# A change to a kernel

A Trainium2 kernel in raw Bass. Each change is traced through the code before it is run; then its result is given, and at the end why.

## The inputs

From the reference program:

~~~python
D_MODEL = 2048
BATCH = 1
SEQ = 512
DEPTH = 1
DEC_BATCH = 8
DEC_SEQ = 8
PAST_LEN = 512
PAGE_SIZE = 128
H_RET = 8
DK_RET = 128
DV_RET = 256
RET_CHUNK = 128
H_SB = 8
D_SB = 128
SB_BLOCK = 128
SB_BIAS_INIT = -8.0
ROPE_BASE = 10000.0
EPS_RMS = 1e-6
EPS_GN = 1e-5
W_RET_QK = H_RET * DK_RET
W_RET_V = H_RET * DV_RET
W_SB = H_SB * D_SB
SPLITS = (W_RET_QK, W_RET_QK, W_RET_V, W_RET_V, W_SB, W_SB, W_SB, W_SB, D_MODEL, D_MODEL)
IN_COLS = 2 * W_RET_QK + 2 * W_RET_V + 4 * W_SB + 2 * D_MODEL
kernel_name = 'retention_stickbreaking_gated_hybrid_step'
_drawn_inputs = setup_inputs
def setup_inputs(seed: int = 0) -> dict:
    key = jax.random.key(seed)
    ks = jax.random.split(key, 14)
    n_pages = PAST_LEN // PAGE_SIZE
    n_used = DEC_BATCH * n_pages
    n_pool = n_used + n_used // 4
    f32 = jnp.float32
    x_prompt = jax.random.normal(ks[0], (BATCH, SEQ, D_MODEL), f32)
    x_sample = jax.random.normal(ks[1], (DEC_BATCH, DEC_SEQ, D_MODEL), f32)
    state_ret = 0.5 * jax.random.normal(ks[2], (DEPTH, DEC_BATCH, H_RET, DK_RET, DV_RET), f32)
    cache_sb_k = jax.random.normal(ks[3], (DEPTH, n_pool, PAGE_SIZE, H_SB, D_SB), f32)
    cache_sb_v = jax.random.normal(ks[4], (DEPTH, n_pool, PAGE_SIZE, H_SB, D_SB), f32)
    page_table = jax.random.permutation(ks[5], n_pool)[:n_used].reshape(DEC_BATCH, n_pages).astype(jnp.int32)
    norm_gain = 1.0 + 0.01 * jax.random.normal(ks[6], (DEPTH, D_MODEL), f32)
    w_in = jax.random.normal(ks[7], (DEPTH, D_MODEL, IN_COLS), f32) * D_MODEL ** -0.5
    sb_bias = SB_BIAS_INIT + 0.1 * jax.random.normal(ks[13], (DEPTH, H_SB), f32)
    ret_gn_gain = 1.0 + 0.01 * jax.random.normal(ks[8], (DEPTH, W_RET_V), f32)
    w_ret_proj = jax.random.normal(ks[9], (DEPTH, W_RET_V, D_MODEL), f32) * W_RET_V ** -0.5
    w_sb_proj = jax.random.normal(ks[10], (DEPTH, W_SB, D_MODEL), f32) * W_SB ** -0.5
    w_out = jax.random.normal(ks[11], (DEPTH, D_MODEL, D_MODEL), f32) * D_MODEL ** -0.5
    final_norm_gain = 1.0 + 0.01 * jax.random.normal(ks[12], (D_MODEL,), f32)
    return {'x_prompt': x_prompt, 'x_sample': x_sample, 'state_ret': state_ret,
            'cache_sb_k': cache_sb_k, 'cache_sb_v': cache_sb_v, 'page_table': page_table,
            'norm_gain': norm_gain, 'w_in': w_in, 'sb_bias': sb_bias, 'ret_gn_gain': ret_gn_gain,
            'w_ret_proj': w_ret_proj, 'w_sb_proj': w_sb_proj, 'w_out': w_out,
            'final_norm_gain': final_norm_gain}
def setup_inputs(seed=0):
    import zlib
    import numpy as np
    out = dict(_drawn_inputs(seed))
    spreads = {}
    factors = {'cache_sb_k': 8.0,
     'cache_sb_v': 8.0,
     'norm_gain': 3.785,
     'sb_bias': 8.0,
     'ret_gn_gain': 8.0,
     'w_sb_proj': 8.0,
     'final_norm_gain': 5.807}
    for name, (base, spread) in spreads.items():
        noise = np.random.default_rng([zlib.crc32(name.encode()), seed]).standard_normal(out[name].shape)
        drawn = base * np.exp(spread * noise) if base else spread * noise
        out[name] = __import__('jax').numpy.asarray(drawn.astype(out[name].dtype))
    for name, factor in factors.items():
        out[name] = (out[name] * factor).astype(out[name].dtype)
    return out
~~~

## The kernel

This version passes the check below. Parts that the changes do not touch are left out, as marked.

~~~python
from contextlib import ExitStack
import numpy as np
import concourse.bass as bass
from concourse import mybir
F32 = mybir.dt.float32
F32R = mybir.dt.float32r
I32 = mybir.dt.int32
ALU = mybir.AluOpType
ACT = mybir.ActivationFunctionType
P = 128
D_MODEL = 2048
SEQ = 512
NB, TS = 8, 8
NS = NB * TS
T = SEQ + NS
# ... lines 16 to 18 left out
DV = 256
PAGES = 4
KT = D_MODEL // P
QK = 4
# ... lines 23 to 30 left out
ZS0, ZN0, ZW = 1280, 1536, 1600
# ... lines 32 to 38 left out
    return out | {"acc_act0": act0, "acc_act1": act1, "acc_dve0": dve0, "acc_dve1": dve1,
                  "acc_read0": act0 + dve0, "acc_read1": act1 + dve1} | more
PER_SB = {k: 2 * v for k, v in _PAIR.items()} | dict(
    z_act0=6, z_act1=1, z_act2=1, z_act3=5, z_dve1=5, z_dve2=5, z_dve3=4, z_read0=6, z_read1=6, z_read2=6, z_read3=9,
    qs=1, zq_ready=2, o_ev=1, lh_done=4, ll_done=3, w_ln=4, l_raw=3, l_ready=3, x_raw=3, x_ready=3, a_ready=4,
    kn=2, vn=2, s_masked=2, ls_low=1, k_out=32, v_out=32, br=1, b_out=16, gate_raw=1, ln_made=1, sig_made=1,
# ... lines 45 to 51 stand in the diff
class Tally:
    def __init__(self, eng, sems):
        self.eng, self.sems, self.n, self.loop = eng, sems, {}, None
    def value(self, name):
        n = self.n.get(name, 0)
        if self.loop is None:
            return n
        i, first, each, _ = self.loop
        return i * each.get(name, 0) + (n - first * each.get(name, 0))
    def take(self, name, k=1):
        self.n[name] = self.n.get(name, 0) + k
        self.eng.wait_ge(self.sems[name], self.value(name))
    def room(self, name, k=1):
        v = self.value(name)
        if not (isinstance(v, int) and v <= 0):
            self.eng.wait_ge(self.sems[name], v)
        self.n[name] = self.n.get(name, 0) + k
# ... lines 69 to 78 left out
    def enter(self, i, first, each):
        self.loop = (i, first, each, dict(self.n))
    def leave(self, turns):
        _, _, each, before = self.loop
        for name, n in self.n.items():
            one = n - before.get(name, 0)
            assert one == (each.get(name, 0) if one else 0), (name, one, each.get(name, 0))
            self.n[name] = before.get(name, 0) + one * turns
        self.loop = None
def build(nc, x_prompt, x_sample, state_ret, cache_k, cache_v, page_table, norm_gain, w_in, sb_bias, gn_gain,
# ... lines 89 to 91 left out
    with ctx:
# ... lines 93 to 96 left out
        S = {n: ctx.enter_context(nc.semaphore(n)) for n in names}
# ... lines 98 to 105 left out
        XH, _ = sb("XH", [P, KT, T], F32R)
        XL, _ = sb("XL", [P, KT, T], F32R)
        t_at = top[0]
        TH, tl_at = sb("TH", [P, 3, 8, HALF], F32R)
        TL, _ = sb("TL", [P, 3, 8, HALF], F32R)
        raw_at = top[0]
        RAW, _ = sb("RAW", [P, 5, 8, P])
        HI, _ = sb("HI", [P, 3, 8, P], F32R)
        LO, _ = sb("LO", [P, 3, 8, P], F32R)
        IDENT, _ = sb("IDENT", [P, P])
        SBB, _ = sb("SBB", [P, H])
        BIAS, _ = sb("BIAS", [P, 1])
        PT, _ = sb("PT", [1, NB * PAGES], I32)
        SSQ, _ = sb("SSQ", [P, 8])
        RSTD, _ = sb("RSTD", [P, 8])
        ws = top[0]
        XN, _ = sb("XN", [P, 5, D_MODEL], at=t_at)
        JUNK, _ = sb("JUNK", [P, D_MODEL], at=raw_at + 2 * 4096)
        QK_, at = sb("QK_", [P, 2, T], at=ws)
        VG, at = sb("VG", [P, 2, T], at=at)
        KN, _ = sb("KN", [P, 5, P], at=at)
        GS_T, _ = sb("GS_T", [P, 2, T], at=at)
        LH, at = sb("LH", [P, ZS0], F32R, at=at)
        NGB, _ = sb("NGB", [P, D_MODEL], at=at)
        RLR, _ = sb("RLR", [P, 8, T], at=at)
        RLB, _ = sb("RLB", [P, 8, T], F32R, at=at)
        KV, at = sb("KV", [P, NB, 4 * P], at=at)
        UO, _ = sb("UO", [P, 2, P], at=at)
        OV, _ = sb("OV", [P, 2, P], at=at)
        ZQ, at = sb("ZQ", [P, 4 * P], at=at)
        RHB, _ = sb("RHB", [P, 8, T], F32R, at=at)
        T1R, _ = sb("T1R", [P, 8, HALF], at=at)
        NGR, _ = sb("NGR", [1, D_MODEL], at=at)
        ZZ, at = sb("ZZ", [P, ZW + 24], at=at)
        LO_, _ = sb("LO_", [P, ZS0], F32R, at=at)
        LL, at = sb("LL", [P, ZW], at=at)
        VN, at = sb("VN", [P, 5, P], at=at)
        QS, at = sb("QS", [P, NS + 24], at=at)
        MATSR, at = sb("MATSR", [P, 2, P], F32R, at=at)
        GG, at = sb("GG", [P, T], at=at)
        KEEP, at = sb("KEEP", [P, 2, NS], at=at)
# ... lines 147 to 149 left out
        TLR, _ = sb("TLR", [P, 3, 8, HALF], at=tl_at)
# ... lines 151 to 155 left out
        RTT, _ = sb("RTT", [P, 2, T], at=at)
# ... lines 157 to 162 left out
        RVT, _ = sb("RVT", [P, 2, T], at=at)
# ... lines 164 to 168 left out
        KD, _ = sb("KD", [P, 4, P], at=at)
        VREP, _ = sb("VREP", [P, 2, 2, 4, 4, TS], at=at)
        VHI, _ = sb("VHI", [P, 2, DV], F32R, at=at + 2048)
        VALL, _ = sb("VALL", [P, 2, DV], at=at + 4096)
# ... lines 173 to 175 left out
        KREP, _ = sb("KREP", [P, 2, 4, 4, TS], at=at)
        KOP, at = sb("KOP", [P, 2, P], F32R, at=at)
        VOP, at = sb("VOP", [P, 2, DV], F32R, at=at)
# ... lines 179 to 202 left out
        GT, _ = sb("GT", [P, 2, T], at=t_at + 50688)
# ... lines 204 to 207 left out
        Z = [ctx.enter_context(nc.psum_tensor(f"Z{s}", [P, 512], F32)) for s in range(4)]
        def acc(s):
            return ACC[s][:, :, 0:HALF]
        def one(ap):
            return ap.rearrange("p (o n) -> p o n", o=1)
# ... lines 213 to 218 left out
        def x_part(kh, th, low=False):
# ... lines 220 to 227 left out
        def _(sp):
            t = Tally(sp, S)
            rot = [0]
            def weights(w, col, half):
                s = rot[0] % 2
                rot[0] += 1
                t.room(f"raw_free{s}")
                src = w[half * 1024:(half + 1) * 1024, bass.ds(col, P)].rearrange("(k p) n -> p k n", p=P)
                sp.dma_start(RAW[:, s], src).then_inc(S[f"raw_in{s}"], 16)
# ... lines 237 to 283 left out
            def pair(w, c1, c2):
                upper_blocks(w, c1, c2)
                lower_blocks(w, c1, c2)
# ... lines 287 to 467 left out
            weights(w_ret[0], 0, 0)
            t.past("lo_made", 6)
            weights(w_ret[0], 0, 1)
            t.skip("lo_made", 7)
            gates_out(d_gr, 12, RQK, 0)
# ... lines 473 to 496 stand in the diff
            block_of(w_out[0], P, 0, 3, "a21_in")
            couple(6)
            block_of(w_out[0], P, 1, 4, "a22_early")
            couple(7)
            def residual(c):
# ... lines 502 to 515 left out
            for k in range(1, 8):
                upper_blocks(w_out[0], 2 * k * P, (2 * k + 1) * P)
                if k == 1:
                    sp.wait_ge(S["lows_made"], 23)
                    sp.wait_ge(S["mg_used"], KT)
# ... lines 521 to 543 left out
        def _(pe):
# ... lines 545 to 605 left out
            for g in range(4):
                t.room(f"z_read{g}")
                pe.matmul(Z[g][:, :], VN[0:1, 0, :], NGR[0:1, g * 512:(g + 1) * 512], start=True, stop=True)\
                    .then_inc(S[f"z_dve{g}"], 1)
# ... lines 610 to 613 left out
            OPER = [(x_part(0, 0), x_part(0, 0, True)), (TH[:, 0], TL[:, 0]), (TH[:, 1], TL[:, 1]),
# ... lines 615 to 644 left out
            def pair(after, oper=OPER, hook=None):
                for n in range(7):
                    product(n, oper, hook)
                    after(n)
                t.skip("hi_made", 7)
                t.skip("lo_made", 7)
                t.skip("comb", 7)
                t.skip("p1_copied")
# ... lines 653 to 683 left out
            def sb_attention(q):
# ... lines 685 to 701 left out
                if q == 1:
# ... lines 703 to 707 left out
                    mm.then_inc(S["z_dve2"], 1)
                    t.room("z_read3")
                    t.settle()
                    transpose(Z[3][0:NS, P:2 * P], VG[:, 0, SEQ:T]).then_inc(S["z_dve3"], 1)
# ... lines 712 to 714 left out
                if q == 4:
# ... lines 716 to 719 left out
                    suffix(0, 0, [1, 2, 3]).then_inc(S["z_dve2"], 1)
                    group_back()
                if q == 5:
                    t.room("z_read2")
                    suffix(1, 0, [2, 3]).then_inc(S["z_dve2"], 1)
                if q == 6:
                    t.room("z_read2")
                    suffix(2, 0, [3])
                    suffix(3, 256, []).then_inc(S["z_dve2"], 1)
# ... lines 729 to 732 left out
                if q == 9:
                    t.take("a_ready", 3)
                    t.take("vn", 2)
                    t.room("z_read2")
                    for j, (o, n) in enumerate(BLK):
                        mm = pe.matmul(Z[2][:, SEQ - n:SEQ], VN[:, j, :], ZZ[:, o:o + n], start=j == 0, stop=j == 3)
                    mm.then_inc(S["z_dve2"], 1)
                if q == 9:
# ... lines 741 to 758 stand in the diff
                    t.room("z_read3")
                    for g in range(2):
                        for c in range(PAGES + 1):
                            for j in range(4):
                                b = 4 * g + j
                                if c == 0:
                                    t.take(f"v_in{b}", 64)
                                a0 = (ZS0 + c * NS if c < PAGES else ZN0) + b * TS
                                mm = pe.matmul(Z[3][32 * j:32 * j + 32, g * P:(g + 1) * P], ZZ[:, a0:a0 + 32],
                                               KV[:, b, c * P:(c + 1) * P] if c < PAGES else VN[:, 4, :],
                                               start=c == 0, stop=c == PAGES)
                    mm.then_inc(S["z_dve3"], 1)
                if q == 12:
                    t.take("o_ev")
                    t.room("z_read3")
                    for g in range(2):
                        mm = transpose(Z[3][:, g * P:(g + 1) * P], OV[:, g, :])
                    mm.then_inc(S["z_dve3"], 1)
            def new_keys():
# ... lines 778 to 780 left out
                mm.then_inc(S["z_act0"], 1)
                t.room("z_read1")
                t.settle()
                transpose(Z[1][0:NS, 0:P], QK_[:, 1, SEQ:T]).then_inc(S["z_dve1"], 1)
            def sb_head(first, new):
                for u in range(2):
                    def after(n):
# ... lines 788 to 796 left out
            def nothing(n):
# ... lines 798 to 825 left out
            def chunk_outputs(g):
# ... lines 827 to 836 left out
                mm.then_inc(S[f"z_dve{g}"], 1)
            def sample_rows(g):
                t.take("st_in0", 32)
                t.take("st_in1", 32)
                if g == 0:
                    t.take("km")
                    t.room("z_read3")
                out = Z[3][:, g * DV:(g + 1) * DV]
                for m in range(2):
                    pe.matmul(out, POP[:, m, g, :, :].rearrange("p b n -> p (b n)"), VOP[:, m, :], start=m == 0, stop=False)
                for j in range(4):
                    b = 4 * g + j
                    mm = pe.matmul(out[32 * j:32 * j + 32, :], QM[:, b * TS:b * TS + 32], ST[:, j // 2, j % 2, :],
# ... lines 850 to 861 stand in the diff
                t.room(f"z_read{g}")
                for c in range(4):
                    mm = transpose(Z[g][:, c * P:(c + 1) * P], ON[:, c, g * P:(g + 1) * P])
                mm.then_inc(S[f"z_dve{g}"], 1)
            def ret_attention(n):
                if n in (1, 2):
# ... lines 868 to 875 stand in the diff
                    t.take("on", 2)
                    t.room("z_read3")
                    t.settle()
                    for q in range(4):
                        mm = transpose(Z[3][:, q * P:(q + 1) * P], ON[:, 4 + q // 2, q % 2 * P:(q % 2 + 1) * P])
                    mm.then_inc(S["z_dve3"], 1)
            def values_by_token():
                t.past("comb", 0)
                for g, z in ((0, 2), (1, 1)):
                    t.room(f"z_read{z}")
# ... lines 886 to 888 left out
            def sample_values():
# ... lines 890 to 895 left out
                mm.then_inc(S["z_act0"], 1)
            def query_key():
# ... lines 898 to 902 left out
                mm.then_inc(S["z_dve0"], 1)
# ... lines 904 to 906 left out
                mm.then_inc(S["z_act1"], 1)
# ... lines 908 to 916 left out
                mm.then_inc(S["z_dve3"], 1)
            def chunk_states():
                t.take("kd")
                t.take("rvn", 2)
                for z, cc in ((1, (0, 1)), (2, (2, 3))):
# ... lines 922 to 925 left out
                    mm.then_inc(S[f"z_dve{z}"], 1)
# ... lines 927 to 935 left out
            def head(attend):
                for u in range(3):
                    def after(n):
# ... lines 939 to 969 left out
            def back(k, src):
# ... lines 971 to 974 left out
                mm.then_inc(S[f"z_dve{k}"], 1)
                t.room(f"z_read{2 + k}")
                t.settle()
                transpose(Z[2 + k][0:NS, 0:P], src[:, k, SEQ:T]).then_inc(S[f"z_dve{2 + k}"], 1)
# ... lines 979 to 991 left out
            for p in range(1, 7):
                def after(n):
# ... lines 994 to 1037 left out
        def _(act):
# ... lines 1039 to 1077 left out
            def hi(n, first=False, pos=None):
# ... lines 1079 to 1092 left out
                act.activation(HI[:, SLOT[pos]], RAW[:, SRC[n]], ACT.Copy).then_inc(S["hi_made"], 1)
            def pair(dst, ready, after, first=False, made=0):
                for n in range(7):
                    if n >= made:
                        hi(n, first)
                    if n == 3:
                        ready()
                        t.past("prod", 1)
                        act.activation(dst[:, 0, 0:HALF], BANK[0], ACT.Copy).then_inc(S["p1_copied"], 1)
                    after(n)
                t.skip("prod", 7)
                t.skip("sum_made", 4)
                t.skip("comb", 7)
# ... lines 1106 to 1120 left out
            def evacuate(s, dst):
                t.take(f"acc_act{s}")
                act.activation(two(dst), acc(s), ACT.Copy).then_inc(S["h0_ev"], 1)
                act.drain().then_inc(S[f"acc_read{s}"], 1)
            def softplus(lo, hi_, parts):
# ... lines 1126 to 1129 left out
                act.activation(LL[:, lo:hi_], LL[:, lo:hi_], ACT.Ln, bias=1.0).then_inc(S["w_ln"], parts)
            def even_keys(b):
                t.take("z_act0")
                act.activation(KV[:, b, :], Z[0][:, :], ACT.Copy).then_inc(S["z_read0"], 1)
            def query_logits(copy):
                t.take("z_act3")
                act.activation(ZQ[:, :], Z[3][:, :], ACT.Copy).then_inc(S["zq_ready"], 1)
                act.drain().then_inc(S["z_read3"], 1)
            def logits_back(g):
# ... lines 1139 to 1143 left out
                act.drain().then_inc(S["z_read3"], 1)
            def weights_of(j):
                o, n = SEG[j]
                t.take("x_ready")
                act.activation(ZZ[:, o:o + n], ZZ[:, o:o + n], ACT.Exp).then_inc(S["a_ready"], 1)
            def sb_attention(n, a):
                if n == 2:
                    act.activation(BIAS[:, 0:1], SBB[:, bass.ds(a, 1)], ACT.Copy)
                    act.drain()
                    for g, (o, m) in enumerate(SEG):
                        t.take(f"z_act{g}")
                        act.activation(ZZ[:, o:o + m], Z[g][:, 0:m], ACT.Identity, scale=SCALE, bias=BIAS[:, 0:1])
                        act.drain().then_inc(S[f"z_read{g}"], 1)
# ... lines 1157 to 1159 left out
                    act.activation(QS[:, 0:NS], QK_[:, 0, SEQ:T], ACT.Copy).then_inc(S["qs"], 1)
                    act.drain().then_inc(S["z_read3"], 1)
# ... lines 1162 to 1164 left out
                if n == 4:
                    even_keys(2)
                    t.take("k_out", 32)
                    for o, m in SEG:
                        t.take("l_ready")
                        act.activation(LH[:, o:o + m], LL[:, o:o + m], ACT.Copy).then_inc(S["lh_done"], 1)
                if n == 5:
                    query_logits(0)
                    t.past("comb", 0)
                    t.room("b_out", 16)
# ... lines 1175 to 1182 left out
                if n == 7:
                    even_keys(6)
                    weights_of(0)
                if n == 8:
                    query_logits(1)
                    weights_of(1)
# ... lines 1189 to 1198 stand in the diff
                    act.activation(ZZ[0:NS, ZN0:ZW], ZZ[0:NS, ZN0:ZW], ACT.Exp).then_inc(S["a_ready"], 1)
            def new_keys():
                t.take("z_act0")
                act.activation(KN[:, 0:4, :], Z[0][:, :].rearrange("p (n d) -> p n d", n=4), ACT.Copy)\
                    .then_inc(S["kn"], 1)
                act.drain().then_inc(S["z_read0"], 1)
            def x_high(to, raw, k):
                act.wait_ge(S["t_raw"], k)
# ... lines 1207 to 1215 stand in the diff
                        sb_attention(7 * u + n, a)
                        if new and 7 * u + n == 10:
# ... lines 1218 to 1224 stand in the diff
                if q == 7:
                    x_high(TH[:, 1], TLR[:, 1], 2)
                    evacuate(1, QK_[:, 1, :])
                if q == 8:
                    x_high(TH[:, 0], TLR[:, 0], 3)
                if q == 10:
# ... lines 1231 to 1253 left out
            def branch_high(k):
                act.activation(RHB[:, k:k + 2, :], RLR[:, k:k + 2, :], ACT.Copy).then_inc(S["rh_done"], 1)
# ... lines 1256 to 1272 left out
            for k in range(16):
# ... lines 1274 to 1285 left out
                act.activation(two(MO[:, s, :]), acc(s), ACT.Copy).then_inc(S["m_ready"], 1)
                act.drain().then_inc(S[f"acc_read{s}"], 1)
            def rstd(lo, hi_):
# ... lines 1289 to 1294 left out
                for c in range(lo, hi_):
                    act.activation(NM5[:, c:c + 1], NM5[:, c:c + 1], ACT.Copy, scale=RS5[:, c:c + 1])
                act.drain()
            def apply_norm(lo, hi_, g):
                rstd(lo, hi_)
                for c in range(lo, hi_):
                    act.activation(ON[:, c, :], Z[g][:, (c - lo) * DV:(c - lo + 1) * DV], ACT.Identity,
                                   scale=RS5[:, c:c + 1], bias=NM5[:, c:c + 1]).then_inc(S["on"], 1)
                act.drain().then_inc(S[f"z_read{g}"], 1)
            def ret_attention(n, a):
                if n == 4:
                    apply_norm(0, 2, 0)
                if n == 5:
                    apply_norm(2, 4, 1)
                if n == 13:
                    apply_norm(4, 6, 3)
# ... lines 1311 to 1323 stand in the diff
                        rows = RVT[:, g, SEQ:T].rearrange("p (b m c n) -> p m b c n", b=4, m=2, c=1)
                        for m in range(2):
                            act.activation(VREP[:, g, m, :, :, :], rows[:, m].broadcast_to([P, 4, 4, TS]), ACT.Copy)
                    rows = RQK[:, 1, SEQ:T].rearrange("p (b m c n) -> p m b c n", b=4, m=2, c=1)
                    for m in range(2):
                        ins = act.activation(KREP[:, m, :, :, :], rows[:, m].broadcast_to([P, 4, 4, TS]), ACT.Copy)
                    ins.then_inc(S["swapped"], 1)
                if n == 17:
                    for g, z in ((0, 2), (1, 1)):
                        t.take(f"z_act{z}")
                        act.activation(RVN[:, 0:4, g * P:(g + 1) * P], Z[z][:, :].rearrange("p (n d) -> p n d", n=4),
                                       ACT.Copy).then_inc(S["rvn"], 1)
                        act.drain().then_inc(S[f"z_read{z}"], 1)
# ... lines 1337 to 1340 left out
                    act.activation(VALL[:, :, :], rows, ACT.Copy, scale=TAB[:, T_MV:T_MV + 1]).then_inc(S["ks_made"], 1)
                    act.drain().then_inc(S["z_read0"], 1)
                if n == 19:
# ... lines 1344 to 1346 left out
                    act.drain().then_inc(S["z_read1"], 1)
            def head(a):
                for u, dst in enumerate((RQK, RVT, RG)):
# ... lines 1350 to 1358 left out
                    def after(n):
# ... lines 1360 to 1369 left out
            for k in range(3, 8):
# ... lines 1371 to 1377 left out
                def after(n):
# ... lines 1379 to 1386 left out
            for u in range(8):
# ... lines 1388 to 1396 left out
                def after(n):
# ... lines 1398 to 1404 left out
            def r_high(k):
                act.activation(XH[:, k:k + 2, :], RRAW[:, k:k + 2, :], ACT.Copy).then_inc(S["rh_done"], 1)
# ... lines 1407 to 1476 left out
            for p in range(7):
                def after(n):
# ... lines 1479 to 1504 left out
        def _(dve):
            t = Tally(dve, S)
            splits = [0]
            def split():
# ... lines 1509 to 1512 left out
                part = slice(s % 2 * QK, (s % 2 + 1) * QK)
# ... lines 1514 to 1522 left out
            def scale_half(a):
                dve.wait_ge(S["rs0"], 1)
                part = slice(a * 1024, (a + 1) * 1024)
# ... lines 1526 to 1555 left out
            def finish(dst):
# ... lines 1557 to 1559 left out
                dve.tensor_tensor(dst[:, 0, HALF:T], dst[:, 0, HALF:T], BANK[3], ALU.add).then_inc(S["comb"], 1)
                dve.drain()
            def sums(early=False):
# ... lines 1563 to 1573 left out
                dve.tensor_tensor(RAW[:, 2], RAW[:, 4], RAW[:, 2], ALU.add).then_inc(S["sum_made"], 1)
            def pair(dst, last, after, made=0):
                if made == 0:
                    lo(0)
                    sums()
                if last is not None:
                    finish(last)
                after(0)
                if made < 3:
                    lo(1)
                after(1)
                if made < 3:
                    lo(2)
                t.take("a12_in", 16)
                dve.tensor_tensor(RAW[:, 4], RAW[:, 1], RAW[:, 4], ALU.subtract).then_inc(S["sum_made"], 1)
                after(2)
                if made < 4:
                    lo(3)
                t.take("p1_copied")
                t.past("prod", 2)
                dve.tensor_tensor(dst[:, 0, HALF:T], dst[:, 0, 0:HALF], BANK[1], ALU.add).then_inc(S["comb"], 1)
                dve.drain()
                after(3)
                lo(4)
                t.past("prod", 3)
                dve.tensor_tensor(dst[:, 1, 0:HALF], dst[:, 0, HALF:T], BANK[2], ALU.add).then_inc(S["comb"], 1)
                dve.drain()
                after(4)
                lo(5)
                t.past("prod", 4)
                dve.tensor_tensor(dst[:, 1, HALF:T], dst[:, 1, 0:HALF], BANK[3], ALU.add).then_inc(S["comb"], 1)
                dve.tensor_tensor(dst[:, 0, HALF:T], dst[:, 0, HALF:T], BANK[3], ALU.add).then_inc(S["comb"], 1)
                after(5)
                lo(6)
                t.past("prod", 5)
                dve.tensor_tensor(dst[:, 0, 0:HALF], dst[:, 0, 0:HALF], BANK[0], ALU.add).then_inc(S["comb"], 1)
                after(6)
                t.skip("hi_made", 7)
                t.skip("prod", 7)
# ... lines 1613 to 1626 left out
            def x_low(to, raw, high):
                t.take("rh_done")
                dve.tensor_tensor(to, raw, high.bitcast(F32), ALU.subtract).then_inc(S["lows_made"], 1)
            def odd_keys(b):
                t.take("z_dve1")
                dve.tensor_copy(KV[:, b, :], Z[1][:, :]).then_inc(S["z_read1"], 1)
# ... lines 1633 to 1636 left out
            def low(dst, src, hi):
                t.take("rh_done")
                dve.tensor_tensor(dst, src, hi.bitcast(F32), ALU.subtract)
            def less_later(j):
                o, n = SEG[j]
                t.take("z_dve2")
                dve.tensor_tensor(ZZ[:, o:o + n], ZZ[:, o:o + n], Z[2][:, 0:n], ALU.subtract).then_inc(S["x_raw"], 1)
                dve.drain().then_inc(S["z_read2"], 1)
            def new_values():
# ... lines 1646 to 1648 left out
                dve.drain().then_inc(S["z_read2"], 1)
                t.take("z_dve3")
                dve.tensor_copy(VN[0:NS, 4, :], Z[3][0:NS, P:2 * P]).then_inc(S["vn"], 1)
                dve.drain().then_inc(S["z_read3"], 1)
            def new_keys():
                t.take("z_dve1")
                dve.tensor_copy(KN[0:NS, 4, :], Z[1][0:NS, 0:P]).then_inc(S["kn"], 1)
                dve.drain().then_inc(S["z_read1"], 1)
            def sb_attention(n):
# ... lines 1658 to 1668 left out
                    less_later(1)
                if n == 7:
                    t.take("ln_made")
                    dve.scalar_tensor_tensor(GG[:, :], VG[:, 1, :], 0.0, GG[:, :], ALU.min, ALU.subtract)\
                        .then_inc(S["gate_raw"], 1)
                if n == 8:
# ... lines 1675 to 1695 stand in the diff
                    t.take("z_dve2")
                    dve.tensor_tensor(GG[:, 0:SEQ], Z[2][:, :], GG[:, 0:SEQ], ALU.mult)
                    dve.drain().then_inc(S["z_read2"], 1)
                if n == 12:
                    t.take("z_dve3")
                    dve.tensor_copy(OV[:, :, :], Z[3][:, 0:256].rearrange("p (g d) -> p g d", g=2))\
                        .then_inc(S["o_ev"], 1)
                    dve.drain().then_inc(S["z_read3"], 1)
                if n == 13:
                    t.take("z_dve3")
                    by_sample = "p (b t) -> p b t"
                    dve.tensor_tensor(GG[:, SEQ:T].rearrange(by_sample, b=NB),
                                      Z[3][:, 0:256].rearrange("p (b s) -> p b s", b=NB)[:, :, 0:TS],
                                      GG[:, SEQ:T].rearrange(by_sample, b=NB), ALU.mult).then_inc(S["br"], 1)
                    dve.drain().then_inc(S["z_read3"], 1)
            def sb_head(new, first=False):
                for u, dst in enumerate((QK_, VG)):
                    def after(n):
# ... lines 1714 to 1751 left out
            dve.memset(ZZ[:, ZN0:ZW + 24], 0.0).then_inc(S["zz_set"], 1)
# ... lines 1753 to 1792 left out
            def prompt_states():
# ... lines 1794 to 1798 left out
                dve.drain().then_inc(S["z_read1"], 1)
                t.take("z_dve2")
                dve.scalar_tensor_tensor(SP_[:, 2, :], SP_[:, 1, :], TAB[:, T_GC:T_GC + 1], Z[2][:, 0:DV],
                                         ALU.mult, ALU.add)
                dve.drain()
                dve.scalar_tensor_tensor(SP_[:, 3, :], SP_[:, 2, :], TAB[:, T_GC:T_GC + 1], Z[2][:, DV:2 * DV],
                                         ALU.mult, ALU.add).then_inc(S["s_ready"], 1)
                dve.drain().then_inc(S["z_read2"], 1)
            def normalise(lo_, hi_, zb):
                for c in range(lo_, hi_):
                    dve.bn_stats(STAT[:, c, :], zb[:, (c - lo_) * DV:(c - lo_ + 1) * DV])
                dve.drain()
                for c in range(lo_, hi_):
                    ins = dve.bn_aggr(MV[:, c, :], STAT[:, c, :])
# ... lines 1813 to 1823 stand in the diff
                t.take(f"z_dve{g}")
                dve.tensor_tensor(RT[:, g, 0:SEQ], Z[g][:, :], RG[:, g, 0:SEQ], ALU.mult)
                dve.drain().then_inc(S[f"z_read{g}"], 1)
            def gated_samples():
                t.take("z_dve3")
                for g in range(2):
# ... lines 1830 to 1833 left out
                    ins = dve.tensor_tensor(RT[:, g, SEQ:T].rearrange(groups, k=4, t=TS), by_token,
                                            RG[:, g, SEQ:T].rearrange(groups, k=4, t=TS), ALU.mult)
                ins.then_inc(S["r_ready"], 1)
                dve.drain().then_inc(S["z_read3"], 1)
            def ret_attention(n):
                if n == 0:
                    prompt_states()
                if n == 3:
                    t.take("z_dve0")
                    normalise(0, 2, Z[0])
# ... lines 1844 to 1860 stand in the diff
                if n == 20:
                    t.take("r_out", 16)
            def rotary(part):
                if part == 0:
                    t.take("swapped")
                    t.skip("swapped")
                    dve.tensor_tensor(RTT[:, :, :], RTT[:, :, :], one(RCS[:, 1, :]).broadcast_to([P, 2, T]), ALU.mult)
                if part == 1:
                    dve.tensor_tensor(RQK[:, :, :], RQK[:, :, :], one(RCS[:, 0, :]).broadcast_to([P, 2, T]), ALU.mult)
                    dve.drain()
                if part == 2:
                    dve.tensor_tensor(RQK[:, :, :], RQK[:, :, :], RTT[:, :, :], ALU.add).then_inc(S["rot"], 1)
            def ret_new(n):
                if n in (10, 11, 12):
                    rotary(n - 10)
                if n == 19:
# ... lines 1877 to 1881 left out
                    dve.drain().then_inc(S["z_read0"], 1)
# ... lines 1883 to 1888 left out
                    dve.drain().then_inc(S["z_read3"], 1)
# ... lines 1890 to 1903 left out
            def head(a):
                for u, dst in enumerate((RQK, RVT, RG)):
                    def after(n):
# ... lines 1907 to 1914 left out
            for k in range(3, 8):
                def after(n):
# ... lines 1917 to 1928 left out
            for u in range(8):
                def after(n):
# ... lines 1931 to 1964 left out
            def operand(j, i):
                if j == 2:
                    ins = dve.tensor_tensor(raw(2, i), quarter_of(0, 1), quarter_of(0, 0), ALU.subtract)
                if j == 0:
                    ins = dve.tensor_tensor(raw(0, i), quarter_of(1, 1), raw(2, i), ALU.subtract)
                if j == 1:
                    ins = dve.tensor_tensor(raw(1, i), quarter_of(1, 1), quarter_of(0, 1), ALU.subtract)
                if j == 3:
                    ins = dve.tensor_tensor(raw(3, i), quarter_of(1, 0), raw(0, i), ALU.subtract)
                ins.then_inc(S["t_made"], 1)
# ... lines 1975 to 2035 left out
            def add(c, s):
# ... lines 2037 to 2045 left out
            def weigh(k, lo_, hi_):
# ... lines 2047 to 2051 left out
                ins = dve.tensor_tensor(cols, cols, one(F2[:, k % 2, :]).broadcast_to([P, m - lo_, 2 * P]), ALU.mult)
                if hi_ == 5:
                    cols = HH[0:NS, 4, 2 * k * P:2 * (k + 1) * P]
                    ins = dve.tensor_tensor(cols, cols, F2[0:NS, k % 2, :], ALU.mult)
# ... lines 2056 to 2058 left out
            for p in range(7):
                def after(n):
# ... lines 2061 to 2130 left out
        def _(pool):
# ... lines 2132 to 2136 left out
            def mask(buf, fill, raw, ready, g):
                t.take(raw)
                t.settle()
                for o in ((0,), (512,), (896, 1152))[g]:
                    ins = causal(buf, o, fill)
# ... lines 2142 to 2205 left out
        to, at = np.arange(32) // TS, np.arange(32) % TS
# ... lines 2207 to 2235 left out
~~~

## The check

Each version is built for the chip and then run in the instruction-level simulator with its race detector on. The run must end, and the outputs must be finite and agree with the reference within bounds. A version can fail by a data race, a semaphore race, a deadlock, NaN or inf, wrong values, a read of memory that it has not written, or a refusal by the build. The simulator fills memory that was never written with NaN and refuses most reads of bytes that still belong to an earlier tile.

## Change 1, to the kernel above

~~~diff
--- before.py
+++ after.py
@@ -45,7 +45,7 @@
     **{f"k_in{b}": 64 for b in range(8)}, **{f"v_in{b}": 64 for b in range(8)})
 PER_PSB = per(4, act0=2, act1=2, m_ready=4, m_out0=32, m_out1=32)
 PER_RET = {k: 3 * v for k, v in _PAIR.items()} | dict(
-    z_act0=1, z_dve0=3, z_dve1=3, z_act1=2, z_dve2=5, z_act2=1, z_dve3=3, z_read0=4, z_read1=5, z_read2=6, z_read3=3, stat=3,
+    z_act0=1, z_dve0=5, z_dve1=3, z_act1=2, z_dve2=3, z_act2=1, z_dve3=3, z_read0=6, z_read1=5, z_read2=4, z_read3=3, stat=3,
     on=6, kd=1, qd=1, p_ready=1, km=1, s_ready=1, st_in0=64, st_in1=64, st_new=4, st_out0=64, st_out1=64, r_ready=1, r_out=16,
     rvn=2, rot=1, tab_in=16, tab_used=1, gain_in=16, gain_used=1, s_out=16, gate_raw=1, ln_made=1, sig_made=1, ks_made=1, swapped=2)
 PER_C = per(4, dve0=1, dve1=1, mg_in0=48, mg_in1=48, mg_used=2, t_ready=2, rh_done=2, merged=2, t_made=4)
@@ -473,24 +473,31 @@
             def merge_in(c, s):
                 for k, src in enumerate((d_gr, d_gs, d_m)):
                     sp.dma_start(MGI[:, s, k, :], src[c]).then_inc(S[f"mg_in{s}"], 16)
+            def merges(i):
+                for k in range(2):
+                    t.take("mg_used")
+                    merge_in(i + 8 * k, k)
             weights(w_ret[0], 8 * P, 0)
             sp.wait_ge(S["g_out0"], 16 * 8)
             merge_in(0, 0)
             weights(w_ret[0], 8 * P, 1)
+            weights(w_ret[0], P, 0)
             gates_out(d_gr, 14, RG, 1)
             sp.wait_ge(S["g_out1"], 16 * 8)
             merge_in(8, 1)
+            weights(w_ret[0], P, 1)
+            weights(w_ret[0], 9 * P, 0)
+            weights(w_ret[0], 9 * P, 1)
+            merges(1)
             def couple(i):
                 for k in range(2):
                     weights(w_ret[0], (i + 8 * k) * P, 0)
                     weights(w_ret[0], (i + 8 * k) * P, 1)
-                for k in range(2):
-                    t.take("mg_used")
-                    merge_in(i + 8 * k, k)
-            with sp.Fori(1, 4) as i:
-                t.enter(i, 1, PER_C)
+                merges(i)
+            with sp.Fori(2, 4) as i:
+                t.enter(i, 2, PER_C)
                 couple(i)
-                t.leave(3)
+                t.leave(2)
             couple(4)
             block_of(w_out[0], 0, 0, 2, "a11_in")
             couple(5)
@@ -741,18 +748,9 @@
                     t.take("ls_low")
                     t.skip("lh_done")
                     t.room("z_read3")
-                    for low in range(2):
-                        part = LO_[:, low * 320:(low + 1) * 320]
-                        pe.matmul(Z[3][:, 0:256], MATSR[:, 0, :], part[:, 0:256], start=low == 0, stop=False)
-                        for c in (3, 2, 1):
-                            pe.matmul(Z[3][:, 0:c * NS].rearrange("p (o n) -> p o n", o=c), MATSR[:, 1, :],
-                                      one(part[:, c * NS:(c + 1) * NS]).broadcast_to([P, c, NS]), start=False, stop=False)
-                        pe.matmul(Z[3][:, 0:256].rearrange("p (o n) -> p o n", o=4), MATSR[0:NS, 1, :],
-                                  one(part[0:NS, 256:320]).broadcast_to([NS, 4, NS]), start=False, stop=low == 1)
-                    for low in range(2):
-                        part = LO_[:, low * 320:(low + 1) * 320]
-                        mm = pe.matmul(Z[3][0:NS, 256:256 + NS], MATSR[0:NS, 0, 0:NS], part[0:NS, 256:320],
-                                       start=low == 0, stop=low == 1)
+                    for m, part in ((0, 0), (1, 0), (1, 512), (0, 512)):
+                        mm = pe.matmul(Z[3][:, 64 * m:320], MATSR[:, m, :], LO_[:, part + 192 * (1 - m):part + 512 - 256 * m],
+                                       start=m == 0 and part == 0, stop=m == 0 and part == 512)
                     mm.then_inc(S["z_dve3"], 1)
                 if q == 11:
                     t.take("a_ready")
@@ -850,12 +848,15 @@
                                    start=False, stop=True)
                 if g == 1:
                     mm.then_inc(S["z_dve3"], 1)
-            def sample_states(j):
+            def sample_states(g):
                 t.room("z_read2")
+                t.room("z_read0")
                 for k in range(2):
-                    mm = pe.matmul(Z[2][:, k * DV:(k + 1) * DV], KOP[32 * j:32 * j + 32, k, :],
-                                   VOP[32 * j:32 * j + 32, k, :], start=True, stop=True)
-                mm.then_inc(S["z_dve2"], 1)
+                    for j, z in ((2 * g, 2), (2 * g + 1, 0)):
+                        mm = pe.matmul(Z[z][:, k * DV:(k + 1) * DV], KOP[32 * j:32 * j + 32, k, :],
+                                       VOP[32 * j:32 * j + 32, k, :], start=True, stop=True)
+                        if k == 1:
+                            mm.then_inc(S[f"z_dve{z}"], 1)
             def normed_back(g):
                 if g == 0:
                     t.take("on", 4)
@@ -868,8 +869,8 @@
                     chunk_outputs(n - 1)
                 if n in (2, 10):
                     sample_rows(n // 10)
-                if n in (2, 4, 10, 11):
-                    sample_states({2: 0, 4: 1, 10: 2, 11: 3}[n])
+                if n in (4, 10):
+                    sample_states(n // 10)
                 if n in (6, 7):
                     normed_back(n - 6)
                 if n == 15:
@@ -1189,10 +1190,12 @@
                     t.take("gate_raw")
                     act.activation(GG[:, :], GG[:, :], ACT.Exp).then_inc(S["sig_made"], 1)
                 if n == 9:
-                    weights_of(2)
                     logits_back(1)
                     act.drain()
                     softplus(ZS0, ZW, 1)
+                    weights_of(2)
+                    t.take("s_masked")
+                    act.activation(LO_[:, 512:1024], LL[:, 0:512], ACT.Copy).then_inc(S["lh_done"], 1)
                 if n == 11:
                     t.take("s_masked")
                     act.activation(ZZ[:, ZS0:ZN0], ZZ[:, ZS0:ZN0], ACT.Exp)
@@ -1207,9 +1210,6 @@
                 act.activation(to, raw, ACT.Copy).then_inc(S["rh_done"], 1)
             def nothing():
                 pass
-            def sample_high():
-                t.take("s_masked")
-                act.activation(LO_[:, 0:320], LL[:, ZS0:ZW], ACT.Copy).then_inc(S["lh_done"], 1)
             def sb_head(a, new, first=False):
                 for u, dst in enumerate((QK_, VG)):
                     def after(n):
@@ -1218,7 +1218,7 @@
                             new_keys()
                         if not new and u == 1:
                             gate_parts(n, QK_, GS_T, QK_)
-                    pair(dst, (nothing, sample_high)[u], after, first and u == 0, 1 if first and u == 0 else 0)
+                    pair(dst, nothing, after, first and u == 0, 1 if first and u == 0 else 0)
             for q in range(16):
                 if q == 3:
                     evacuate(0, QK_[:, 0, :])
@@ -1311,13 +1311,13 @@
                 if n == 18:
                     act.dma_start(d_r[bass.ds(2 * a, 2)].rearrange("c p n -> p c n"), RT[:, :, :]).then_inc(S["r_out"], 16)
             def ret_new(n):
-                if n == 8:
+                if n == 9:
                     t.past("comb", 0)
                     t.settle()
                     for a, b in ((0, 64), (64, 0)):
                         ins = act.activation(RTT[b:b + 64, :, :], RQK[a:a + 64, :, :], ACT.Copy)
                     ins.then_inc(S["swapped"], 1)
-                if n == 15:
+                if n == 16:
                     t.past("comb", 0)
                     t.take("rot")
                     for g in range(2):
@@ -1675,21 +1675,26 @@
                     less_later(2)
                 if n == 9:
                     t.take("w_ln")
-                    dve.scalar_tensor_tensor(LL[:, ZS0:ZW], ZZ[:, ZS0:ZW], 0.0, LL[:, ZS0:ZW], ALU.max, ALU.add)
+                    dve.scalar_tensor_tensor(LL[:, 256:512], ZZ[:, ZS0:ZN0], 0.0, LL[:, ZS0:ZN0], ALU.max, ALU.add)
+                    dve.scalar_tensor_tensor(LL[:, 192:256], ZZ[:, ZN0:ZW], 0.0, LL[:, ZN0:ZW], ALU.max, ALU.add)
                     dve.drain()
-                    dve.tensor_tensor(LL[0:NS, ZN0:ZW], LL[0:NS, ZN0:ZW], KEEP[0:NS, 0, :], ALU.mult)\
-                        .then_inc(S["s_masked"], 1)
+                    dve.tensor_tensor(LL[:, 192:256], LL[:, 192:256], KEEP[:, 0, :], ALU.mult)
+                    for c in (2, 1, 0):
+                        dve.drain()
+                        ins = dve.tensor_tensor(LL[:, c * NS:(c + 1) * NS], LL[:, 320 + c * NS:320 + (c + 1) * NS],
+                                                LL[:, (c + 1) * NS:(c + 2) * NS], ALU.add)
+                    ins.then_inc(S["s_masked"], 1)
                     t.take("sig_made")
                     dve.tensor_tensor(GG[:, :], GG[:, :], VG[:, 1, :], ALU.mult)
                     dve.drain()
                     t.skip("lh_done", 3)
                     t.take("lh_done")
-                    dve.tensor_tensor(LO_[:, 320:640], LL[:, ZS0:ZW], LO_[:, 0:320].bitcast(F32), ALU.subtract)\
+                    dve.tensor_tensor(LO_[:, 0:512], LL[:, 0:512], LO_[:, 512:1024].bitcast(F32), ALU.subtract)\
                         .then_inc(S["ls_low"], 1)
                 if n == 10:
                     t.take("z_dve3")
-                    dve.tensor_tensor(ZZ[:, ZS0:ZN0], ZZ[:, ZS0:ZN0], Z[3][:, 0:256], ALU.subtract)
-                    dve.tensor_tensor(ZZ[0:NS, ZN0:ZW], ZZ[0:NS, ZN0:ZW], Z[3][0:NS, 256:256 + NS], ALU.subtract)
+                    dve.tensor_tensor(ZZ[:, ZS0:ZN0], ZZ[:, ZS0:ZN0], Z[3][:, 64:320], ALU.subtract)
+                    dve.tensor_tensor(ZZ[0:NS, ZN0:ZW], ZZ[0:NS, ZN0:ZW], Z[3][0:NS, 0:NS], ALU.subtract)
                     dve.drain().then_inc(S["z_read3"], 1)
                     dve.tensor_tensor(ZZ[0:NS, ZN0:ZW], ZZ[0:NS, ZN0:ZW], KEEP[0:NS, 1, :], ALU.min)\
                         .then_inc(S["s_masked"], 1)
@@ -1813,11 +1818,12 @@
                 ins.then_inc(S["stat"], 1)
             def sample_state(j):
                 s = j % 2
-                t.take("z_dve2")
+                z = 2 - 2 * s
+                t.take(f"z_dve{z}")
                 dve.scalar_tensor_tensor(ST[:, s, :, :], ST[:, s, :, :], TAB[:, T_G8:T_G8 + 1],
-                                         Z[2][:, :].rearrange("p (k e) -> p k e", k=2), ALU.mult, ALU.add)\
+                                         Z[z][:, :].rearrange("p (k e) -> p k e", k=2), ALU.mult, ALU.add)\
                     .then_inc(S["st_new"], 1)
-                dve.drain().then_inc(S["z_read2"], 1)
+                dve.drain().then_inc(S[f"z_read{z}"], 1)
                 if j == 3:
                     dve.drain().then_inc(S["tab_used"], 1)
             def gated(g):
@@ -1844,17 +1850,15 @@
                 if n == 4:
                     t.take("z_dve1")
                     normalise(2, 4, Z[1])
+                if n == 5:
                     sample_state(0)
-                if n == 6:
                     sample_state(1)
                 if n in (8, 9):
                     gated(n - 8)
-                if n == 11:
-                    sample_state(2)
                 if n == 12:
                     t.take("z_dve3")
                     normalise(4, 6, Z[3])
-                if n == 13:
+                    sample_state(2)
                     sample_state(3)
                 if n == 16:
                     gated_samples()
~~~

### Trace

1. Hunks in order.
 - `PER_RET`: z_dve0 3→5, z_dve2 5→3, z_read0 4→6, z_read2 6→4.
 - SP: the first couple's weights and merges are peeled. `weights(w_ret[0], P, 0)` moves before `gates_out(d_gr, 14, RG, 1)`. The loop becomes `Fori(2, 4)`.
 - PE q==9: the suffix for sample logits becomes four matmuls on Z[3][:, 0:320] from `LO_[:, 0:1024]`.
 - PE `sample_states(g)`: two row tiles into Z[2] and Z[0], at n 4 and 10.
 - ACT n==9: `weights_of(2)` moves after the softplus; the high copy goes to `LO_[:, 512:1024]`. `sample_high` goes.
 - ACT `ret_new`: 8→9 and 15→16.
 - DVE n==9/10: packed LL[:, 0:512], new Z[3] columns.
 - DVE `sample_state`: bank 2 or 0, calls at n 5, 5, 12, 12.

2. Counts. z_dve0 in a head: chunk outputs, sample j=1, `normed_back(0)`, sample j=3, query_key, which is 5. z_dve2: prompt states, j=0, j=2, which is 3. The reads move the same two increments from z_read2 to z_read0: 6-2=4 and 4+2=6. The constants agree, so the `leave` assertion holds.

3. SP tallies. Before the loop one turn's work is now done: weights P and 9P, both halves, and two `mg_used`. At i=2, `value` is 2·each + n − 2·each = n; at i=3 it is n + each. `leave(2)` takes n from one traced turn to two. The total is turns 1, 2, 3 as before. Slots: rot alternates by half, and each call pair keeps half 0 in slot 1, half 1 in slot 0.

4. Can SP block at `weights(w_ret[0], P, 0)` before `merge_in(8, 1)`? It needs slot 1 released by column 8P, whose two halves are already issued, as is `merge_in(0, 0)`. The merge of chunk 8 needs the result of the 8P product, so it comes after its operands were consumed. `weights(P, 1)` comes after `merge_in(8, 1)`. Whether an engine waits on g_out1 before releasing that slot lies in omitted lines; nothing printed shows such a wait.

5. Layout on DVE. LL[:, 256:512] gets chunks 0..3, LL[:, 192:256] the new keys. c=2: LL[128:192] = LL[448:512] (chunk 3) + LL[192:256] (new). c=1: LL[64:128] = LL[384:448] (chunk 2) + LL[128:192]. c=0: LL[0:64] = LL[320:384] (chunk 1) + LL[64:128]. So block c of LL[0:256] is the sum of everything later than chunk c, for c=3 the new keys alone. A drain precedes each add and follows both first writes. This matters, since the Trainium skill's Vector engine page says the pipeline flush alone does not make a same-engine read after write safe.

6. The matmuls. m=0, part=0: output columns 0:320, operand LO_[192:512], 320 wide: new keys land in 0:64, chunks in 64:320. m=1, part=0: output 64:320, operand LO_[0:256]. m=1, part=512: operand LO_[512:768]. m=0, part=512: LO_[704:1024]. Widths match. The old code applied MATSR[1] to each later chunk separately; by linearity the presummed blocks give the same. The single start covers all 320 columns, so every column is set before the adds. DVE reads 64:320 and [0:NS, 0:NS], matching.

7. Rows 64..127 of the new-key block are now contracted. ZZ[:, ZN0:ZW+24] is memset to 0.0 on all partitions and the printed exp touches only [0:NS], so the softplus there is ln 2, finite. It is multiplied by `KEEP[:, 0, :]`. Does KEEP hold zeros there? It is allocated [P, 2, NS]; its fill is in omitted lines. A mask built by the same-sample condition over 128 partitions gives 0 at partition ≥ 64 against columns < 64. The printed lines do not show it, so this remains an open risk.

8. LO_ and LL share a start (`LO_, _ = sb(..., at=at)` then `LL, at = sb(..., at=at)`). Does the packed LL destroy live prompt lows? PE's suffixes end at q==6 with the head's fourth z_dve2, and DVE's `less_later(2)` at n 8 takes it before n==9. ACT writes LO_[512:1024] after `take("s_masked")`, which follows that. ACT reads 0:512 and writes 512:1024, disjoint. DVE's LO_[0:512] = LL[0:512] − LO_[512:1024] is elementwise exactly in place, after `take("lh_done")`. Both LO_ halves are written through the F32R tensor, as a matmul operand.

9. Reuse in the next head: PE's read of LO_ ends with z_dve3; DVE n==10 takes it, then increments s_masked, which ACT takes at n==11. The next softplus on LL is later. Closed.

10. Deadlock at ACT n==9? ACT now does `logits_back(1)` before the third a_ready, while PE q==9 waits `a_ready, 3`. PE's q==9 block is followed directly by `take("ls_low")`, which itself descends from `logits_back(1)`; so the transposes feeding it were issued before the a_ready wait. ACT's s_masked wait needs DVE n==9, which needs w_ln (already issued) and no later ACT work; sig_made precedes n==9. s_masked is still taken twice, lh_done still incremented four times. No cycle.

11. `sample_states(0)` at PE n==4. Room z_read0 needs ACT `apply_norm(0, 2, 0)` at n 4, which needs stat from DVE n 3; neither needs PE beyond product 4. Room z_read2 needs DVE n 0. DVE n==5 takes z_dve2 then z_dve0 (z = 2 − 2s gives 2, 0). PE n==6 `normed_back(0)` waits for the drain of that read. `sample_states(1)` at n==10 waits for gated(0) at n 8, and DVE n==12 consumes it. The order in z_dve0 is 3, 5, 8, 12, 19 on DVE, the same as on PE.

12. Do two row tiles collide in PSUM? The Trainium skill's PSUM page warns of different row tiles writing one bank. Here j=2g writes only Z[2] and j=2g+1 only Z[0]. Within a bank both k use one row tile and disjoint columns; the second start clears bits, not data. The increment is on k==1 of each bank. ST is overwritten only after these, which follow `sample_rows` on PE.

13. State DMAs: st_new 1 comes at n 5 instead of 4, st_new 3 at n 12 instead of 11; the second and fourth are earlier. The waits on them are in omitted lines; all moves stay inside one pair.

14. `ret_new` moves: RTT is filled at ACT n==9, DVE `rotary(0)` takes it at n 10. KREP (over KOP) is written at n==16 after `past("comb", 0)` and rot; PE's last KOP read at n 10 was observed by DVE n 12. Safe.

15. Weighing: no certain fault appears. The riskiest new access is `KEEP[:, 0, :]` on rows 64..127, whose fill is unprinted; next are the SP order around `gates_out` and the shared LL/LO_ bytes, the latter closed by `less_later(2)` and `take("lh_done")`. The forecast is a pass.

Verdict before the run: it passes the check (chance of passing: 80 in 100).

### Result

The version passed the check.

## Why change 1 passed

A near version read memory that it had not written, or went out of bounds:

~~~text
RuntimeError: Attempt to read data for sbuf tensor LL_81 (id: 38) accessed memory that's potentially conflicting with
  - LO__80 (line 104, 
~~~

From that version to this one:

~~~diff
--- before.py
+++ after.py
@@ -1196,5 +1196,5 @@
                     weights_of(2)
                     t.take("s_masked")
-                    act.activation(LO_[:, 0:512], LL[:, 0:512], ACT.Copy).then_inc(S["lh_done"], 1)
+                    act.activation(LO_[:, 512:1024], LL[:, 0:512], ACT.Copy).then_inc(S["lh_done"], 1)
                 if n == 11:
                     t.take("s_masked")
@@ -1690,5 +1690,5 @@
                     t.skip("lh_done", 3)
                     t.take("lh_done")
-                    dve.tensor_tensor(LO_[:, 512:1024], LL[:, 0:512], LO_[:, 0:512].bitcast(F32), ALU.subtract)\
+                    dve.tensor_tensor(LO_[:, 0:512], LL[:, 0:512], LO_[:, 512:1024].bitcast(F32), ALU.subtract)\
                         .then_inc(S["ls_low"], 1)
                 if n == 10:
~~~

The easiest place to break is the memory shared by `LL` and `LO_`: both are allocated with `at=at` before `at` moves, so they start at the same byte. The change packs raw logs into `LL[:, 0:512]`, and DVE needs them again after ACT has made the rounded copy.

The passing version sends that copy to `LO_[:, 512:1024]`. The raw bytes keep belonging to `LL` until DVE's one instruction reads `LL[:, 0:512]` and `LO_[:, 512:1024]` and writes `LO_[:, 0:512]`, elementwise in place. ACT's `t.take("s_masked")` and DVE's `t.take("lh_done")` order the two steps.

The near version copied to `LO_[:, 0:512]`, over its own source, and DVE then read `LL[:, 0:512]`. The message names `LL_81` against `LO__80`; that DVE read is the likely one, since only these two instructions differ. The deciding rule is the checker's refusal to read bytes now owned by another tensor, together with the code's allocation. By the code, the values would suffer too: the subtraction would find the rounded values in both operands and lose the low part (not run).

The four matmuls use the same halves: the low parts at 0, the rounded parts at 512, with `start` only on the first product, which covers all 320 columns.

The trace in hindsight. The forecast was right. Step 8 decided it: it noticed the common start, found ACT's source and destination disjoint, and found DVE's write exactly in place. The result settles, for the simulator, step 7's doubt about `KEEP` on rows 64 to 127, whose fill is left out, and step 4's about the order around `gates_out`. Step 4's claim about what the chunk 8 merge needs, step 7's `ln 2`, step 10's placing of the transposes before the wait and step 13's state DMAs rested on left-out lines or a guess. Step 12's separation by bank follows the PSUM page's row-tile rule; the pass itself shows nothing about the chip.

To carry over. When a high/low split is repacked into two tensors that share a start address, check that the rounded copy does not land on raw values still to be read, and that the final in-place write matches its source element by element.
